# A change to a kernel

A Trainium2 kernel in Tile. Each change is traced through the code before it is run; then its result is given, and at the end why.

## The inputs

From the reference program:

~~~python
D_MODEL = 1024
BATCH = 1
SEQ = 256
DEPTH = 1
GDN_HEAD_K = 128
GDN_HEAD_V = 128
GDN_HEADS = D_MODEL // GDN_HEAD_V
GDN_CONV = 4
GDN_CHUNK = 64
GDN_QK_DIM = GDN_HEADS * GDN_HEAD_K
GDN_V_DIM = GDN_HEADS * GDN_HEAD_V
GDN_CONV_DIM = 2 * GDN_QK_DIM + GDN_V_DIM
ATT_HEAD_DIM = 128
ATT_HEADS = D_MODEL // ATT_HEAD_DIM
ATT_KV_HEADS = 2
ATT_Q_DIM = ATT_HEADS * ATT_HEAD_DIM
ATT_KV_DIM = ATT_KV_HEADS * ATT_HEAD_DIM
IDX_HEADS = 8
IDX_DIM = 64
TOPK_MAX = 256
Q_BLOCK = 128
ROPE_THETA = 500000.0
ROPE_FRACTION = 4
D_FF = 4 * D_MODEL
EPS = 1e-6
IN_SPLITS = (GDN_CONV_DIM, GDN_V_DIM, GDN_HEADS, GDN_HEADS,
             ATT_Q_DIM, ATT_KV_DIM, ATT_KV_DIM,
             IDX_HEADS * IDX_DIM, IDX_DIM, IDX_HEADS,
             D_MODEL, D_MODEL)
IN_PROJ_DIM = (GDN_CONV_DIM + GDN_V_DIM + 2 * GDN_HEADS + ATT_Q_DIM + 2 * ATT_KV_DIM
               + IDX_HEADS * IDX_DIM + IDX_DIM + IDX_HEADS + 2 * D_MODEL)
CHUNK = 64
HEAD_DIM = 64
N_RET_HEADS = 8
def setup_inputs(seed=0):
    out = dict(first_inputs(seed))
    for name, value in second_inputs(seed + 1).items():
        if name != "x":
            out[name + "_2"] = value
    return out
def setup_inputs(seed=0):
    import zlib
    import numpy as np
    out = dict(_drawn_inputs(seed))
    spreads = {}
    factors = {'gdn_norm_g': 7.23,
     'q_norm_g': 8.0,
     'k_norm_g': 8.0,
     'norm_mlp_g': 2.917,
     'g_mix_2': 4.637,
     'g_ret_out_2': 8.0,
     'g_fox_q_2': 8.0,
     'g_fox_k_2': 8.0,
     'g_xattn_2': 8.0,
     'g_mem_2': 8.0,
     'g_xq_2': 8.0,
     'g_xk_2': 8.0,
     'g_ffn_2': 15.438}
    for name, (base, spread) in spreads.items():
        noise = np.random.default_rng([zlib.crc32(name.encode()), seed]).standard_normal(out[name].shape)
        drawn = base * np.exp(spread * noise) if base else spread * noise
        out[name] = __import__('jax').numpy.asarray(drawn.astype(out[name].dtype))
    for name, factor in factors.items():
        out[name] = (out[name] * factor).astype(out[name].dtype)
    return out
~~~

## The kernel

This version passes the check below. Parts that the changes do not touch are left out, as marked.

~~~python
import math
from contextlib import ExitStack
import numpy as np
import concourse.bass as bass
import concourse.tile as tile
from concourse import mybir
F32 = mybir.dt.float32
F32R = mybir.dt.float32r
BF16 = mybir.dt.bfloat16
I32 = mybir.dt.int32
AF = mybir.ActivationFunctionType
OP = mybir.AluOpType
AX = mybir.AxisListType
PSUM = bass.MemoryType.PSUM
DRAM = bass.MemoryType.DRAM
D = 1024
S = 256
EPS = 1e-6
# ... lines 19 to 56 left out
    def rope(theta, rot):
        inv = np.float32(theta) ** (-np.arange(0, rot, 2, dtype=np.float32) / np.float32(rot))
        ang = (np.arange(S, dtype=np.float32)[:, None] * inv[None, :].astype(np.float32)).astype(np.float32)
        co, si = np.cos(ang), np.sin(ang)
        cc = np.concatenate([co, co], 1).reshape(2, 128, rot).transpose(1, 0, 2)
        ss = np.concatenate([-si, si], 1).reshape(2, 128, rot).transpose(1, 0, 2)
        return cc, ss
    for nm, theta, rot in (("a", 500000.0, 32), ("i", 500000.0, 16)):
        cc, ss = rope(theta, rot)
# ... lines 66 to 68 left out
    s_, t_ = np.arange(128)[:, None], np.arange(256)[None, :]
    ok = t_ // 64 >= s_ // 64
    dec = np.exp(lg[None, :, None] * np.abs(t_ - s_)[:, None, :]) * ok[:, None, :] * 64.0 ** -0.5
    cc, ss = rope(10000.0, 64)
    rot = np.concatenate([cc.reshape(128, 128), ss.reshape(128, 128)], 1).astype(np.float32)
    return c, dec.astype(np.float32).reshape(128, 2048), rot
class Kern:
    def __init__(self, tc, aps, dbg=None):
        self.tc, self.nc, self.a, self.dbg = tc, tc.nc, aps, dbg or {}
        self.V, self.S, self.G, self.T = tc.nc.vector, tc.nc.scalar, tc.nc.gpsimd, tc.nc.tensor
    def dump(self, name, ap):
        if name in self.dbg:
            self.nc.sync.dma_start(self.dbg[name], ap)
    def ps(self, shape, tag="ms"):
        return self.psum.tile(shape, F32, name=tag, tag=tag, bufs=BANKS[tag])
    def sm_tile(self, shape, name, bufs=2):
        return self.small.tile(shape, F32, name=name, tag=name, bufs=bufs)
    def rsqrt(self, v, shape, name):
        V = self.V
        y = self.sm_tile(shape, "rs_" + name)
        t = self.sm_tile(shape, "rt_" + name)
        V.tensor_scalar(y.bitcast(I32), v.bitcast(I32), -0.5, 1597463007.0, op0=OP.mult, op1=OP.add)
        for _ in range(3):
            V.tensor_tensor(t, y, y, op=OP.mult)
            V.scalar_tensor_tensor(t, t, -0.5, v, op0=OP.mult, op1=OP.mult)
            V.scalar_tensor_tensor(y, t, 1.5, y, op0=OP.add, op1=OP.mult)
        return y
    def mean_rsqrt(self, ss, n, shape, name, eps=EPS):
        v = self.sm_tile(shape, "rv_" + name)
        self.V.tensor_scalar(v, ss, 1.0 / n, eps, op0=OP.mult, op1=OP.add)
        return self.rsqrt(v, shape, name)
    def log1p(self, u, shape, name):
        V = self.V
# ... lines 102 to 104 left out
        V.tensor_scalar(s2, u, 2.0, None, op0=OP.add)
        V.reciprocal(s2, s2)
        V.tensor_tensor(s, u, s2, op=OP.mult)
        V.tensor_tensor(s2, s, s, op=OP.mult)
        V.tensor_scalar(q, s2, 1.0 / 17.0, None, op0=OP.mult)
        for k in range(7, 0, -1):
            V.scalar_tensor_tensor(q, q, 1.0 / (2 * k + 1), s2, op0=OP.add, op1=OP.mult)
# ... lines 112 to 134 stand in the diff
                    self.mm(pt[t][:, :n], xh[:, k0 + k, ts], h[:, k], k0 + k == 0, False)
                    self.mm(pt[t][:, :n], xl[:, k0 + k, ts], h[:, k], False, False)
            for t in range(2):
                ts = slice(t * 128, t * 128 + 128)
                for k in range(4):
                    self.mm(pt[t][:, :n], xh[:, k0 + k, ts], l[:, k], False, k0 + k == nk - 1)
        for t in range(2):
            evac(t, pt[t][:, :n])
    def dense_ch(self, xT, w, c0, n, evac, tag=("mm", "mm"), halves=False):
        xh, xl = xT
        pc = [self.piece(w[k0 * 128:(k0 + 4) * 128, c0:c0 + n], 4, n) for k0 in (0, 4)]
        if halves:
            pts = [self.ps([128, 2, 256], tag[j // 256]) for j in range(0, n, 256)]
            for i, (h, l) in enumerate(pc):
                for j, pt in enumerate(pts):
                    for m in range(2):
                        cs = slice(j * 256 + m * 128, j * 256 + m * 128 + 128)
# ... lines 152 to 171 left out
    def xT_tiles(self, where=None):
        pool, th, tl = where or (self.act, "hTh", "hTl")
        return (pool.tile([128, 8, 256], F32R, name="xTh", tag=th), pool.tile([128, 8, 256], F32R, name="xTl", tag=tl))
    def transposed(self, src, gcol=None, xT=None, half=None):
        xh, xl = xT = xT or self.xT_tiles()
# ... lines 177 to 192 left out
    def sumsq(self, src, name):
        ss = self.sm_tile([128, 2], "ss_" + name)
        for t in range(2):
            junk = self.tmp.tile([128, 1024], BF16, name="junk", tag=self.jtag, bufs=2 if self.jtag == "pT" else 1)
            self.S.activation(junk, src[:, t], AF.Square, accum_out=ss[:, t:t + 1])
        return ss
    def rope(self, x, cc, ss, nh, half, tag):
        G = self.G
        w = 2 * half
        t1 = self.tmp.tile([128, nh, w], F32, name="rp1", tag=self.rtag or "rp1", bufs=self.nw if self.rtag else 1)
        t2 = self.tmp.tile([128, nh, w], F32, name="rp2", tag=self.rtag or "rp2", bufs=self.nw if self.rtag else 1)
        def b(a):
            return a[:, None, :].to_broadcast([128, nh, a.shape[1]])
        G.tensor_tensor(t2[:, :, :half], x[:, :, half:w], b(ss[:, :half]), op=OP.mult)
        G.tensor_tensor(t2[:, :, half:], x[:, :, :half], b(ss[:, half:w]), op=OP.mult)
        G.tensor_tensor(t1, x[:, :, :w], b(cc), op=OP.mult)
        G.tensor_tensor(x[:, :, :w], t1, t2, op=OP.add)
    @staticmethod
    def bcast(v):
        return bass.AP(tensor=v.tensor, offset=v.offset, ap=[[0, 128], [1, v.shape[0]]])
    def load_x(self, eng):
        x = self.res.tile([128, 2, 1024], F32, name="x", tag="res")
        for t in range(2):
            eng.dma_start(x[:, t], self.a["x"][0, t * 128:t * 128 + 128, :])
        return x
    def mixer1(self, xin):
# ... lines 219 to 229 stand in the diff
        v88 = lambda x: x.rearrange("p a b -> p (a b)")[:, :704].rearrange("p (k n) -> p k n", k=8)
        wk = w.rearrange("(k p) n -> p k n", p=128)
        self.nc.sync.dma_start(v88(raw)[:, :, :16], wk[:, :, 4096:4112])
# ... lines 233 to 246 stand in the diff
        V.tensor_copy(nar, pq[:, :, :88])
        V.tensor_scalar(nar[:, :, 80:88], nar[:, :, 80:88], 8.0 ** -0.5 * 64.0 ** -0.5, None, op0=OP.mult)
        sh = [128, 2, 8]
        b8 = lambda ap: ap[:, None, :].to_broadcast(sh)
        xa = self.sm_tile(sh, "xa")
# ... lines 252 to 257 left out
        S.activation(na, self.r1["a_log"], AF.Exp)
        V.tensor_scalar(na, na, -1.0, None, op0=OP.mult)
        lp = self.log1p(ex[:, :, :8], sh, "g")
        gt = self.sm_tile(sh, "gt")
        V.scalar_tensor_tensor(gt, xa, 0.0, lp, op0=OP.max, op1=OP.add)
        V.tensor_tensor(gt, gt, b8(na), op=OP.mult)
# ... lines 264 to 270 stand in the diff
        V.tensor_copy(gc, pg)
        eg = self.sm_tile([128, 8], "eg")
        S.activation(eg, gc[:, 1], AF.Exp)
        neg = self.sm_tile([128, 8], "neg")
# ... lines 275 to 292 stand in the diff
        cw = self.p["conv_w"]
        ssk = self.sm_tile([128, 2, 8], "ssk")
        ssq = self.sm_tile([128, 2, 8], "ssq")
        st = {}
        def conv(ct, u, ys):
# ... lines 298 to 320 left out
        def chunk(base, which):
            def evac(j, pt):
                for m in range(2):
# ... lines 324 to 328 left out
                    else:
# ... lines 330 to 334 left out
                        for t in range(2):
                            T.transpose(p[:, t, m], y[:, t * 128:t * 128 + 128], self.ident)
                        if m == 1:
                            for t in range(2):
                                o = nv[:, t * 8 + h - 1:t * 8 + h + 1]
                                V.tensor_tensor(o, p[:, t], nk[:, t, h - 1:h + 1, None].to_broadcast([128, 2, 128]),
# ... lines 341 to 413 stand in the diff
                for j in range(4):
                    T.matmul(p[:, j], BT[:, 4 * g + j], TT[:, 4 * g + j], start=True, stop=True)
                V.tensor_tensor(PM[:, 4 * g:4 * g + 4], p, mask[:, None, :].to_broadcast([128, 4, 128]), op=OP.mult)
            for g in range(4):
                sl = slice(4 * g, 4 * g + 4)
                pt_ = self.ps([128, 4, 128], "lv")
                for u in range(4 * g, 4 * g + 4):
                    T.matmul(pt_[:, u - 4 * g], X[:, u], PM[:, u], start=True, stop=True)
                px = self.ps([128, 4, 128], "lv")
                for u in range(4 * g, 4 * g + 4):
                    T.matmul(px[:, u - 4 * g], PM[:, u], X[:, u], start=True, stop=True)
                V.tensor_tensor(TT[:, sl], TT[:, sl], pt_, op=OP.add)
                V.tensor_tensor(X[:, sl], X[:, sl], px, op=OP.add)
        def last(t):
            p = self.ps([128, 8, 64], "lv")
            for h in range(8):
                u = 8 * t + h
                T.matmul(p[64:, h], BT[:64, u, 64:], TT[:64, u, :64], start=True, stop=True)
            pm = PM[:, 8 * t:8 * t + 8, :64]
            V.tensor_copy(pm[64:], p[64:])
            p2 = self.ps([128, 8, 64], "lv")
            for h in range(8):
# ... lines 436 to 457 stand in the diff
                u = 8 * t + 4 * g + j
                T.matmul(p[:, j], X[:, u], nv[:, u], start=True, stop=True)
            V.tensor_tensor(out[:, 4 * g:4 * g + 4], p,
                            cj[:, t, 4 * g:4 * g + 4, None].to_broadcast([128, 4, 128]), op=OP.mult)
        def o_norm(t, g, o):
            hs = slice(4 * g, 4 * g + 4)
            junk = tmp.tile([128, 128], BF16, name="jk", tag="jk1", bufs=1)
            for j in range(4):
                S.activation(junk, o[:, j], AF.Square, accum_out=so[:, t, 4 * g + j:4 * g + j + 1])
            v = self.sm_tile([128, 4], "ov")
            V.tensor_tensor(v, cq[:, t, hs], cq[:, t, hs], op=OP.mult)
            V.tensor_tensor(v, v, so[:, t, hs], op=OP.mult)
# ... lines 470 to 484 stand in the diff
                                dec[:, 4 * g:4 * g + 4, None].to_broadcast([128, 4, 128]), op=OP.mult)
                p = self.ps([128, 4, 128], "lv")
                for j in range(4):
                    h = 4 * g + j
                    T.matmul(p[:, j], ktok[:, h], yd[:, h], start=True, stop=True)
                S.copy(S1[:, 4 * g:4 * g + 4], p)
            for g in range(2):
                p = self.ps([128, 4, 128], "lv")
# ... lines 493 to 503 left out
                p = self.ps([128, 4, 128], "lv")
# ... lines 505 to 508 left out
            for g in range(2):
                hs = slice(4 * g, 4 * g + 4)
                for t in range(2):
                    p = self.ps([128, 4, 128], "lv")
                    for j in range(4):
                        h = 4 * g + j
                        T.matmul(p[:, j], PT[:, 8 * t + h], (y0, y1)[t][:, h], start=True, stop=True)
                    if t:
                        V.tensor_tensor(oo[:, 1, hs], PM[:, hs], p, op=OP.add)
                    else:
                        S.copy(oo[:, 0, hs], p)
# ... lines 520 to 549 stand in the diff
                hs = [(b % 2) + 2 * (per * (b // 2) + j) for j in range(per)]
                p = self.ps([128, per, nk_])
                for j, h in enumerate(hs):
                    o = 64 * (h % 2)
                    T.matmul(p[:, j], iqT[o:o + 64, h // 2, t * 128:t * 128 + 128], iqT[o:o + 64, 4, :nk_],
# ... lines 555 to 568 left out
        av = b1.tile([128, 2, 256], F32, name="av")
        qT = b1.tile([128, 10, 256], F32, name="qT")
        def qk_evac(t, p, h0, n, gname):
            q = tmp.tile([128, 4, 128], F32, name="aq", tag="pre", bufs=2)
            S.copy(q[:, :n].rearrange("p h d -> p (h d)"), p)
            ss = self.sm_tile([128, 4], "aqs")
            junk = tmp.tile([128, 128], BF16, name="jk", tag="jk2", bufs=1)
            for j in range(n):
                S.activation(junk, q[:, j], AF.Square, accum_out=ss[:, j:j + 1])
            rr = self.mean_rsqrt(ss[:, :n], 128, [128, n], f"aq{n}")
            for j in range(n):
                V.scalar_tensor_tensor(q[:, j], q[:, j], rr[:, j:j + 1], self.r1[gname], op0=OP.mult, op1=OP.mult)
            self.rope(q[:, :n], c["acc"].rearrange("p (t r) -> p t r", t=2)[:, t],
                      c["ass"].rearrange("p (t r) -> p t r", t=2)[:, t], n, 16, f"a{n}")
# ... lines 583 to 602 stand in the diff
            js = slice(b * per, b * per + per)
            for j in range(per):
                V.tensor_tensor_reduce(e[:, j], p[:, j], am[t], 1.0, -3e38, op0=OP.add, op1=OP.max,
                                       accum_out=mx[:, b * per + j:b * per + j + 1])
            V.tensor_scalar(mx[:, js], mx[:, js], -sc_, None, op0=OP.mult)
# ... lines 608 to 619 stand in the diff
            V.tensor_copy(pT, pp)
            po = self.ps([128, per, 128])
            for j in range(per):
                kv = (4 * hg + b * per + j) // 4
                for s2 in range(t + 1):
                    T.matmul(po[:, j], pT[:, j * (t + 1) + s2], av[:, s2, kv * 128:kv * 128 + 128], start=s2 == 0,
# ... lines 626 to 673 stand in the diff
    def add_proj(self, xT, w, x, then):
        xh, xl = xT
        acc = [[self.ps([128, 512], g) for g in gs] for gs in (("mm", "mm"), ("mm", "lv"))]
        for i in range(2):
            for ch in range(2):
                sl = slice(ch * 512, ch * 512 + 512)
                h, l = self.piece(w[i * 512:i * 512 + 512, sl], 4, 512)
                for t in range(2):
                    ts = slice(t * 128, t * 128 + 128)
# ... lines 683 to 685 left out
                for t in range(2):
                    ts = slice(t * 128, t * 128 + 128)
# ... lines 688 to 694 left out
        V, S, G, a = self.V, self.S, self.G, self.a
# ... lines 696 to 698 left out
        acc = [[self.ps([128, 512], g) for g in gs] for gs in (("mm", "mm"), ("mm", "lv"))]
# ... lines 700 to 728 left out
        V = self.V
# ... lines 730 to 734 left out
        V.tensor_tensor(self.rm2, self.rm, self.rm, op=OP.mult)
        return self.transposed(mem, self.p["g_mem_2"], self.xT_tiles((self.xm, "mTh", "mTl")))
    def down(self, hid, w, r0, nk, acc, first, last, then=None):
        hh, hl = hid
        for ch in range(2):
# ... lines 740 to 754 left out
    def mixer2(self, x, hT, memT):
        V, S, G, T = self.V, self.S, self.G, self.T
        b2, tmp, c, a = self.b2, self.tmp, self.c, self.a
# ... lines 758 to 760 left out
        V.tensor_tensor(r2, r, r, op=OP.mult)
        dect = b2.tile([128, 8, 256], F32, name="dect", tag="dect")
        self.nc.gpsimd.dma_start(dect.rearrange("p h t -> p (h t)"), a["dec"])
        raw = self.wraw.tile([128, 4, 512], F32, name="raw", tag="raw")
        whi = self.whi.tile([128, 4, 512], F32R, name="whi", tag="whi")
# ... lines 766 to 770 left out
        pn = self.ps([128, 512], "mm")
# ... lines 772 to 777 left out
        pq = self.ps([128, 2, 8])
        for t in range(2):
            T.transpose(pq[:, t], fT[:8, t * 128:t * 128 + 128], self.ident[:8, :8])
        sh = [128, 2, 8]
# ... lines 782 to 788 left out
        V.scalar_tensor_tensor(lf, fx, 0.0, lf, op0=OP.min, op1=OP.subtract)
# ... lines 790 to 802 left out
            def f(t, p):
                q = tmp.tile([128, 8, 64], F32, name="rq", tag="w", bufs=self.nw)
                S.activation(q.rearrange("p h d -> p (h d)"), p, AF.Copy, scale=r[:, t:t + 1])
                self.rope(q, rot[:, 0, t], rot[:, 1, t], 8, 32, "r")
                pa = self.ps([128, 4, 128])
                qf = q.rearrange("p h d -> p (h d)")
                for j in range(4):
                    T.transpose(pa[:, j], qf[:, j * 128:j * 128 + 128], self.ident)
                S.copy(rT[nm][:, :, t * 128:t * 128 + 128], pa)
# ... lines 812 to 828 left out
                p = self.ps([128, 2, 256], "lv")
                p1 = self.ps([128, 2, 128], "lv")
# ... lines 831 to 868 left out
            fT_[nm] = b2.tile([128, 8, 256], F32, name=nm + "T", tag=nm + "T")
# ... lines 870 to 901 left out
                    p = self.ps([128, 2, nk_], "lv")
# ... lines 903 to 940 left out
                q = tmp.tile([128, 2, 256], F32, name="xh", tag="w", bufs=self.nw)
# ... lines 942 to 969 left out
        for ch in range(2):
            self.dense_tok(memT, a["w_xkv_2"], ch * 512, 512, xh_evac(xkT, ch, rm, rm2, "g_xk_2"))
        xT = self.xT_tiles()
# ... lines 973 to 976 left out
        V.tensor_tensor(rx2, rx, rx, op=OP.mult)
        xqT = b2.tile([128, 8, 256], F32, name="xqT", tag="fqT")
        for ch in range(2):
            self.dense_tok(xT, a["w_xq_2"], ch * 512, 512, xh_evac(xqT, ch, rx, rx2, "g_xq_2"))
        for ch in range(2):
# ... lines 982 to 1012 left out
        hT = self.xT_tiles()
# ... lines 1014 to 1016 left out
    def ffn2(self, x, hT):
        V, S, a, c = self.V, self.S, self.a, self.c
        r = self.mean_rsqrt(self.sumsq(x, "x"), D, [128, 2], "x")
        dg = self.tmp.tile([128, 2, 128], F32, name="dgr", tag="dgr", bufs=1)
# ... lines 1021 to 1027 left out
        acc = [[self.ps([128, 512], g) for g in gs] for gs in (("mm", "mm"), ("mm", "lv"))]
# ... lines 1029 to 1045 left out
        def then(ch):
            sl = slice(ch * 512, ch * 512 + 512)
# ... lines 1048 to 1052 left out
        for i, (c0, n) in enumerate(cuts):
# ... lines 1054 to 1056 left out
    def run(self):
        tc, nc, a = self.tc, self.nc, self.a
        with ExitStack() as ctx:
            E = ctx.enter_context
            self.consts = E(tc.tile_pool(name="consts", bufs=1))
# ... lines 1062 to 1072 stand in the diff
            self.p = {k: par[:, lo:hi] for k, (lo, hi) in PARAM.items()}
            self.ident = self.c["ident"]
# ... lines 1075 to 1086 stand in the diff
                self.xm = c23.enter_context(tc.tile_pool(name="xm", bufs=1))
                with ExitStack() as c2:
                    self.tmp = c2.enter_context(tc.tile_pool(name="tmp2", bufs=2))
                    self.jtag = "junk"
                    self.dump("x1", x)
                    hT, memT = self.mlp1(x, hT)
                    self.dump("x2", x)
                with ExitStack() as c3:
                    self.b2 = c3.enter_context(tc.tile_pool(name="b2", bufs=1))
                    self.tmp = c3.enter_context(tc.tile_pool(name="tmp3", bufs=2))
                    row = self.b2.tile([128, ROW2_N], F32, name="row2")
# ... lines 1098 to 1100 left out
                    hT = self.mixer2(x, hT, memT)
            with ExitStack() as c4:
                self.tmp = c4.enter_context(tc.tile_pool(name="tmp4", bufs=2))
# ... lines 1104 to 1111 left out
    par = []
# ... lines 1113 to 1138 left out
~~~

## The check

Each version is built for the chip and then run in the instruction-level simulator with its race detector on. The run must end, and the outputs must be finite and agree with the reference within bounds. A version can fail by a data race, a semaphore race, a deadlock, NaN or inf, wrong values, a read of memory that it has not written, or a refusal by the build. The simulator fills memory that was never written with NaN and refuses most reads of bytes that still belong to an earlier tile. Tile gives a tile its slot at its first write; tiles of one tag take their slots in the order in which the code first writes them, while other ready work may be reordered; a deadlock over slots is found when the kernel is built.

## Change 1, to the kernel above

~~~diff
--- before.py
+++ after.py
@@ -112,23 +112,26 @@
         V.scalar_tensor_tensor(q, q, 1.0, s, op0=OP.add, op1=OP.mult)
         V.tensor_scalar(q, q, 2.0, None, op0=OP.mult)
         return q
-    def piece(self, src, nk, ncols):
+    def piece(self, src, nk, ncols, parts=1):
         raw = self.wraw.tile([128, 4, 512], F32, name="raw", tag="raw")
         hi = self.whi.tile([128, 4, 512], F32R, name="whi", tag="whi")
         lo = self.wlo.tile([128, 4, 512], F32R, name="wlo", tag="wlo")
         r = raw[:, :nk, :ncols]
         h, l = hi[:, :nk, :ncols], lo[:, :nk, :ncols]
-        self.nc.sync.dma_start(r, src.rearrange("(k p) n -> p k n", p=128))
-        self.S.copy(h, r)
-        self.V.tensor_sub(l, r, h.bitcast(F32))
+        v = src.rearrange("(k p) n -> p k n", p=128)
+        for i in range(parts):
+            k = slice(i * nk // parts, (i + 1) * nk // parts)
+            self.nc.sync.dma_start(r[:, k], v[:, k])
+            self.S.copy(h[:, k], r[:, k])
+            self.V.tensor_sub(l[:, k], r[:, k], h[:, k].bitcast(F32))
         return h, l
     def mm(self, out, l, r, start, stop):
         self.T.matmul(out, l, r, start=start, stop=stop, skip_group_check=True)
-    def dense_tok(self, xT, w, c0, n, evac, nk=8):
+    def dense_tok(self, xT, w, c0, n, evac, nk=8, parts=1):
         xh, xl = xT
         pt = [self.ps([128, 512], "mm") for _ in range(2)]
         for k0 in range(0, nk, 4):
-            h, l = self.piece(w[k0 * 128:(k0 + 4) * 128, c0:c0 + n], 4, n)
+            h, l = self.piece(w[k0 * 128:(k0 + 4) * 128, c0:c0 + n], 4, n, parts)
             for t in range(2):
                 ts = slice(t * 128, t * 128 + 128)
                 for k in range(4):
@@ -219,11 +222,32 @@
         V, S, G, T = self.V, self.S, self.G, self.T
         b1, tmp, c, w = self.b1, self.tmp, self.c, self.a["w_in"]
         tri = c["tri"]
-        cs = lambda n: c[n][:, None, :].to_broadcast([128, 4, 128])
-        r = self.mean_rsqrt(self.sumsq(xin, "x"), D, [128, 2], "x")
-        for t in range(2):
-            V.tensor_scalar(xin[:, t], xin[:, t], r[:, t:t + 1], None, op0=OP.mult)
-        hT = self.transposed(xin, self.p["norm_mix_g"])
+        xh, xl = hT = self.xT_tiles()
+        g = self.p["norm_mix_g"]
+        for t in range(2):
+            ts = slice(t * 128, t * 128 + 128)
+            ss = self.sm_tile([128, 1], "ssx")
+            junk = tmp.tile([128, 1024], BF16, name="junk", tag=self.jtag, bufs=2)
+            S.activation(junk, xin[:, t], AF.Square, accum_out=ss)
+            r = self.mean_rsqrt(ss, D, [128, 1], f"x{t}")
+            V.tensor_scalar(xin[:, t], xin[:, t], r, None, op0=OP.mult)
+            for b in range(2):
+                p = self.ps([128, 4, 128])
+                for k in range(4):
+                    T.transpose(p[:, k], xin[:, t, (4 * b + k) * 128:(4 * b + k + 1) * 128], self.ident)
+                for k in range(4):
+                    kt = 4 * b + k
+                    S.activation(xh[:, kt, ts], p[:, k], AF.Copy, scale=g[:, kt:kt + 1])
+                    V.scalar_tensor_tensor(xl[:, kt, ts], p[:, k], g[:, kt:kt + 1], xh[:, kt, ts].bitcast(F32),
+                                           op0=OP.mult, op1=OP.subtract)
+        iqT = b1.tile([128, 5, 256], F32, name="iqT")
+        iqs = []
+        def idx_evac(t, p):
+            iq = tmp.tile([128, 10, 64], F32, name="iq", tag="pre", bufs=2)
+            S.copy(iq[:, :8].rearrange("p h d -> p (h d)"), p)
+            iqs.append(iq)
+        self.dense_tok(hT, w, 5648, 512, idx_evac, parts=2)
+        self.rest()
         raw = self.wraw.tile([128, 4, 512], F32, name="raw", tag="raw")
         whi = self.whi.tile([128, 4, 512], F32R, name="whi", tag="whi")
         wlo = self.wlo.tile([128, 4, 512], F32R, name="wlo", tag="wlo")
@@ -233,14 +257,14 @@
         self.nc.sync.dma_start(v88(raw)[:, :, 16:], wk[:, :, 6160:6232])
         S.copy(v88(whi), v88(raw))
         V.tensor_sub(v88(wlo), v88(raw), v88(whi).bitcast(F32))
-        pn = self.ps([128, 512], "mm")
+        pn = self.ps([128, 512], "lv")
         for k in range(8):
             self.mm(pn[:88, :256], v88(whi)[:, k], hT[0][:, k], k == 0, False)
             self.mm(pn[:88, :256], v88(whi)[:, k], hT[1][:, k], False, False)
             self.mm(pn[:88, :256], v88(wlo)[:, k], hT[0][:, k], False, k == 7)
         nT = tmp.tile([128, 256], F32, name="nT", tag="cacc")
         S.copy(nT[:88], pn[:88, :256])
-        pq = self.ps([128, 2, 128])
+        pq = self.ps([128, 2, 128], "lv")
         for t in range(2):
             T.transpose(pq[:, t, :88], nT[:88, t * 128:t * 128 + 128], self.ident[:88, :88])
         nar = b1.tile([128, 2, 88], F32, name="nar")
@@ -264,7 +288,7 @@
         beta = self.sm_tile(sh, "beta")
         V.tensor_scalar(beta, ex[:, :, 8:], 1.0, None, op0=OP.add)
         V.reciprocal(beta, beta)
-        pg = self.ps([128, 2, 8])
+        pg = self.ps([128, 2, 8], "lv")
         for t in range(2):
             T.matmul(pg[:, t], tri, gt[:, t], start=True, stop=True)
         gc = self.sm_tile(sh, "gc")
@@ -275,18 +299,33 @@
         V.tensor_scalar(neg, eg, -1.0, None, op0=OP.mult)
         W = b1.tile([128, 16, 128], F32, name="W", tag="WX")
         for q in range(4):
-            pb = self.ps([128, 4, 128])
+            pb = self.ps([128, 4, 128], "lv")
             for j in range(4):
-                u = 4 * q + j
-                t, h = divmod(u, 8)
-                T.matmul(pb[:, j], gt[:, t, h:h + 1].to_broadcast([128, 128]), tri, start=True, stop=True)
+                t, h = divmod(4 * q + j, 8)
+                T.transpose(pb[:, j], gc[:, t, h:h + 1].to_broadcast([128, 128]), self.ident)
             for j in range(4):
-                u = 4 * q + j
-                t, h = divmod(u, 8)
-                V.scalar_tensor_tensor(W[:, u], pb[:, j], gc[:, t, h:h + 1], c["cmT"], op0=OP.subtract, op1=OP.min)
+                t, h = divmod(4 * q + j, 8)
+                V.scalar_tensor_tensor(W[:, 4 * q + j], pb[:, j], gc[:, t, h:h + 1], c["cmT"], op0=OP.subtract,
+                                       op1=OP.min)
             S.activation(W[:, 4 * q:4 * q + 4], W[:, 4 * q:4 * q + 4], AF.Exp)
         dec = self.sm_tile([128, 8], "dec")
         V.tensor_copy(dec, W[:, 0:8, 127])
+        def idx_rest(t):
+            iq = iqs[t]
+            V.tensor_copy(iq[:, 8], nar[:, t, 16:80])
+            self.rope(iq[:, :9], c["icc"].rearrange("p (t r) -> p t r", t=2)[:, t],
+                      c["iss"].rearrange("p (t r) -> p t r", t=2)[:, t], 9, 8, "i")
+            G.tensor_copy(iq[:, 9], iq[:, 8])
+            iqf = iq.rearrange("p h d -> p (h d)")
+            pa = self.ps([128, 4, 128])
+            pb = self.ps([128, 128])
+            for j in range(5):
+                o = pa[:, j] if j < 4 else pb
+                T.transpose(o, iqf[:, j * 128:j * 128 + 128], self.ident)
+            S.copy(iqT[:, :4, t * 128:t * 128 + 128], pa)
+            V.tensor_copy(iqT[:, 4, t * 128:t * 128 + 128], pb)
+        for t in range(2):
+            idx_rest(t)
         yt = [b1.tile([128, 8, 2, 128], F32, name=f"yqk{t}", tag=("zg", "yqk1")[t]) for t in range(2)]
         ktok = b1.tile([128, 8, 128], F32, name="ktok")
         nv = b1.tile([128, 16, 128], F32, name="nv", tag="nv")
@@ -341,73 +380,72 @@
                                                 op=OP.mult)
                             st[2] = None
             return evac
-        for ch in (2, 3):
-            self.dense_ch(hT, w, ch * 512, 512, chunk(ch * 4, 0))
-        vk = self.sm_tile(sh, "vk")
-        V.tensor_scalar(vk, ssk, EPS, None, op0=OP.add)
-        rk = self.rsqrt(vk, sh, "k")
-        nk = self.sm_tile(sh, "nk")
-        V.tensor_tensor(nk, vk, rk, op=OP.mult)
-        cj = self.sm_tile(sh, "cj")
-        V.tensor_tensor(cj, rk, rk, op=OP.mult)
-        V.tensor_tensor(cj, cj, beta, op=OP.mult)
-        cn = self.sm_tile(sh, "cn")
-        V.tensor_scalar(cn, cj, -1.0, None, op0=OP.mult)
-        for ch in (0, 1):
-            self.dense_ch(hT, w, ch * 512, 512, chunk(ch * 4, 1))
+        def k_factors():
+            vk = self.sm_tile(sh, "vk")
+            V.tensor_scalar(vk, ssk, EPS, None, op0=OP.add)
+            rk = self.rsqrt(vk, sh, "k")
+            nk = self.sm_tile(sh, "nk")
+            V.tensor_tensor(nk, vk, rk, op=OP.mult)
+            cj = self.sm_tile(sh, "cj")
+            V.tensor_tensor(cj, rk, rk, op=OP.mult)
+            V.tensor_tensor(cj, cj, beta, op=OP.mult)
+            cn = self.sm_tile(sh, "cn")
+            V.tensor_scalar(cn, cj, -1.0, None, op0=OP.mult)
+            return nk, cj, cn
         BT = b1.tile([128, 16, 128], F32, name="BT", tag="BT")
         PT = b1.tile([128, 16, 128], F32, name="PT")
-        for t in range(2):
-            for hp in range(4):
-                p = self.ps([128, 2, 2, 128])
-                for m in range(2):
-                    h = 2 * hp + m
-                    T.matmul(p[:, m], yt[t][:, h, 0], yt[t][:, h], start=True, stop=True)
-                for m in range(2):
-                    u = t * 8 + 2 * hp + m
-                    V.scalar_tensor_tensor(BT[:, u], p[:, m, 0], cn[:, t, 2 * hp + m:2 * hp + m + 1], W[:, u],
-                                           op0=OP.mult, op1=OP.mult)
-                u = t * 8 + 2 * hp
-                V.tensor_tensor(PT[:, u:u + 2], p[:, :, 1], W[:, u:u + 2], op=OP.mult)
+        def products(t, dst, which):
+            for g in range(2):
+                p = self.ps([128, 4, 128], "lv")
+                for m in range(4):
+                    h = 4 * g + m
+                    T.matmul(p[:, m], yt[t][:, h, 0], yt[t][:, h, which], start=True, stop=True)
+                u = t * 8 + 4 * g
+                if which == 0:
+                    for m in range(4):
+                        V.scalar_tensor_tensor(dst[:, u + m], p[:, m], cn[:, t, 4 * g + m:4 * g + m + 1], W[:, u + m],
+                                               op0=OP.mult, op1=OP.mult)
+                else:
+                    V.tensor_tensor(dst[:, u:u + 4], p, W[:, u:u + 4], op=OP.mult)
         bd = c["bd"]
-        dg = tmp.tile([128, 16, 16], F32, name="dg", tag="dg", bufs=1)
-        V.tensor_scalar(dg, BT[:, :, 0:16], bd[:, 0:1], None, op0=OP.mult)
-        for b in range(1, 8):
-            V.scalar_tensor_tensor(dg, BT[:, :, 16 * b:16 * b + 16], bd[:, b:b + 1], dg, op0=OP.mult, op1=OP.add)
-        d1 = self.dram.tile([16, 128, 16], F32, name="d1")
-        d2 = self.dram.tile([2, 16, 128, 16], F32, name="d2")
-        self.nc.gpsimd.dma_start(d1.rearrange("u p i -> p u i"), dg)
-        L = tmp.tile([128, 16, 16], F32, name="L", tag="sco")
-        self.nc.gpsimd.dma_start(L.rearrange("q j i -> q (j i)"),
-                                 d1.rearrange("u p i -> (u p i)").rearrange("(q e) -> q e", q=128))
-        TB = tmp.tile([128, 2, 16, 16], F32, name="TB", tag="tb", bufs=1)
-        sc = tmp.tile([128, 16, 16], F32, name="scr", tag="dg", bufs=1)
-        T0 = TB[:, 0]
-        V.memset(T0.rearrange("q i c -> q (i c)"), 0.0)
-        V.memset(T0.rearrange("q i c -> q (i c)")[:, ::17], 1.0)
-        for i in range(1, 16):
-            V.tensor_tensor(sc[:, :i, :i], T0[:, :i, :i].rearrange("q j c -> q c j"),
-                            L[:, :i, i][:, None, :].to_broadcast([128, i, i]), op=OP.mult)
-            V.tensor_reduce(T0[:, i, :i], sc[:, :i, :i], axis=AX.X, op=OP.add)
-        V.tensor_copy(TB[:, 1], T0.rearrange("q i c -> q c i"))
-        self.nc.gpsimd.dma_start(d2.rearrange("m u p i -> m (u p i)").rearrange("m (q e) -> q m e", q=128),
-                                 TB.rearrange("q m i c -> q m (i c)"))
-        cb = tmp.tile([128, 2, 16, 16], F32, name="cb", tag="tb", bufs=1)
-        for m in range(2):
-            self.nc.gpsimd.dma_start(cb[:, m], d2[m].rearrange("u p i -> p u i"))
-        for ch in (4, 5):
-            self.dense_ch(hT, w, ch * 512, 512, chunk(ch * 4, 2))
-        self.dump("nv", nv)
-        TT = b1.tile([128, 16, 128], F32, name="TT", tag="TT")
-        X = b1.tile([128, 16, 128], F32, name="X", tag="WX")
-        bdb = bd[:, None, :, None].to_broadcast([128, 8, 8, 16])
-        for t in range(2):
-            us = slice(8 * t, 8 * t + 8)
-            V.tensor_tensor(X[:, us].rearrange("p u (b i) -> p u b i", b=8),
-                            cb[:, 1, us][:, :, None, :].to_broadcast([128, 8, 8, 16]), bdb, op=OP.mult)
-            G.tensor_tensor(TT[:, us].rearrange("p u (b i) -> p u b i", b=8),
-                            cb[:, 0, us][:, :, None, :].to_broadcast([128, 8, 8, 16]), bdb, op=OP.mult)
-        PM = b1.tile([128, 16, 128], F32, name="PM", tag="zg")
+        def blocks():
+            dg = tmp.tile([128, 16, 16], F32, name="dg", tag="dg", bufs=1)
+            V.tensor_scalar(dg, BT[:, :, 0:16], bd[:, 0:1], None, op0=OP.mult)
+            for b in range(1, 8):
+                V.scalar_tensor_tensor(dg, BT[:, :, 16 * b:16 * b + 16], bd[:, b:b + 1], dg, op0=OP.mult, op1=OP.add)
+            d1 = self.dram.tile([16, 128, 16], F32, name="d1")
+            d2 = self.dram.tile([2, 16, 128, 16], F32, name="d2")
+            G.dma_start(d1.rearrange("u p i -> p u i"), dg)
+            L = tmp.tile([128, 16, 16], F32, name="L", tag="L", bufs=1)
+            G.dma_start(L.rearrange("q j i -> q (j i)"),
+                        d1.rearrange("u p i -> (u p i)").rearrange("(q e) -> q e", q=128))
+            TB = tmp.tile([128, 2, 16, 16], F32, name="TB", tag="tb", bufs=1)
+            sc = tmp.tile([128, 16, 16], F32, name="scr", tag="dg", bufs=1)
+            T0 = TB[:, 0]
+            V.memset(T0.rearrange("q i c -> q (i c)"), 0.0)
+            V.memset(T0.rearrange("q i c -> q (i c)")[:, ::17], 1.0)
+            for i in range(1, 16):
+                V.tensor_tensor(sc[:, :i, :i], T0[:, :i, :i].rearrange("q j c -> q c j"),
+                                L[:, :i, i][:, None, :].to_broadcast([128, i, i]), op=OP.mult)
+                V.tensor_reduce(T0[:, i, :i], sc[:, :i, :i], axis=AX.X, op=OP.add)
+            V.tensor_copy(TB[:, 1], T0.rearrange("q i c -> q c i"))
+            G.dma_start(d2.rearrange("m u p i -> m (u p i)").rearrange("m (q e) -> q m e", q=128),
+                        TB.rearrange("q m i c -> q m (i c)"))
+            cb = tmp.tile([128, 2, 16, 16], F32, name="cb", tag="tb", bufs=1)
+            for m in range(2):
+                G.dma_start(cb[:, m], d2[m].rearrange("u p i -> p u i"))
+            return cb
+        def expand(cb):
+            TT = b1.tile([128, 16, 128], F32, name="TT", tag="TT")
+            X = b1.tile([128, 16, 128], F32, name="X", tag="WX")
+            bdb = bd[:, None, :, None].to_broadcast([128, 8, 8, 16])
+            for t in range(2):
+                us = slice(8 * t, 8 * t + 8)
+                V.tensor_tensor(X[:, us].rearrange("p u (b i) -> p u b i", b=8),
+                                cb[:, 1, us][:, :, None, :].to_broadcast([128, 8, 8, 16]), bdb, op=OP.mult)
+                G.tensor_tensor(TT[:, us].rearrange("p u (b i) -> p u b i", b=8),
+                                cb[:, 0, us][:, :, None, :].to_broadcast([128, 8, 8, 16]), bdb, op=OP.mult)
+            return TT, X
         def level(mask):
             for g in range(4):
                 p = self.ps([128, 4, 128], "lv")
@@ -436,22 +474,14 @@
                 u = 8 * t + h
                 T.matmul(p2[:64, h], pm[64:, h], X[64:, u, 64:], start=True, stop=True)
             S.copy(X[:64, 8 * t:8 * t + 8, 64:], p2[:64])
-        level(c["e32"])
-        level(c["e64"])
-        for t in range(2):
-            last(t)
-        self.dump("X", X)
-        yy = b1.tile([128, 16, 128], F32, name="yy", tag="TT")
-        ys = b1.tile([128, 16, 128], F32, name="ys", tag="BT")
-        y0, y1, yd, S1 = yy[:, :8], yy[:, 8:], ys[:, :8], ys[:, 8:]
-        cq = self.sm_tile(sh, "cq")
-        V.tensor_scalar(cq, ssq, EPS, None, op0=OP.add)
-        cq = self.rsqrt(cq, sh, "q")
-        V.tensor_scalar(cq, cq, 128.0 ** -0.5, None, op0=OP.mult)
         so = self.sm_tile(sh, "so")
         of = self.sm_tile(sh, "of")
-        gb = self.res.tile([128, 2, 1024], F32, name="gb", tag="res")
-        oo = b1.tile([128, 2, 8, 128], F32, name="oo", tag="nv")
+        def q_factors():
+            cq = self.sm_tile(sh, "cq")
+            V.tensor_scalar(cq, ssq, EPS, None, op0=OP.add)
+            cq = self.rsqrt(cq, sh, "q")
+            V.tensor_scalar(cq, cq, 128.0 ** -0.5, None, op0=OP.mult)
+            return cq
         def solve(t, g, out):
             p = self.ps([128, 4, 128], "lv")
             for j in range(4):
@@ -470,15 +500,11 @@
             V.tensor_scalar(v, v, 1.0 / 128, EPS, op0=OP.mult, op1=OP.add)
             f = self.rsqrt(v, [128, 4], "o")
             V.tensor_tensor(of[:, t, hs], f, cq[:, t, hs], op=OP.mult)
-        def merge(g, zg):
-            sl = slice(g * 512, g * 512 + 512)
-            for t in range(2):
-                for j in range(4):
-                    h = 4 * g + j
-                    z = zg[:, t, h * 128:(h + 1) * 128]
-                    V.scalar_tensor_tensor(z, oo[:, t, h], of[:, t, h:h + 1], z, op0=OP.mult, op1=OP.mult)
-                V.tensor_tensor(zg[:, t, sl], zg[:, t, sl], gb[:, t, sl], op=OP.add)
         def gdn():
+            yy = b1.tile([128, 16, 128], F32, name="yy", tag="TT")
+            ys = b1.tile([128, 16, 128], F32, name="ys", tag="BT")
+            y0, y1, yd, S1 = yy[:, :8], yy[:, 8:], ys[:, :8], ys[:, 8:]
+            oo = b1.tile([128, 2, 8, 128], F32, name="oo", tag="nv")
             for g in range(2):
                 solve(0, g, y0)
                 V.tensor_tensor(yd[:, 4 * g:4 * g + 4], y0[:, 4 * g:4 * g + 4],
@@ -520,30 +546,13 @@
             for g in range(2):
                 for t in range(2):
                     o_norm(t, g, oo[:, t, 4 * g:4 * g + 4])
-        gdn()
-        zg = b1.tile([128, 2, 1024], F32, name="zg", tag="zg")
-        iqT = b1.tile([128, 5, 256], F32, name="iqT")
-        def idx_evac(t, p):
-            iq = tmp.tile([128, 10, 64], F32, name="iq", tag="pre", bufs=2)
-            S.copy(iq[:, :8].rearrange("p h d -> p (h d)"), p)
-            V.tensor_copy(iq[:, 8], nar[:, t, 16:80])
-            self.rope(iq[:, :9], c["icc"].rearrange("p (t r) -> p t r", t=2)[:, t],
-                      c["iss"].rearrange("p (t r) -> p t r", t=2)[:, t], 9, 8, "i")
-            G.tensor_copy(iq[:, 9], iq[:, 8])
-            iqf = iq.rearrange("p h d -> p (h d)")
-            pa = self.ps([128, 4, 128])
-            pb = self.ps([128, 128])
-            for j in range(5):
-                o = pa[:, j] if j < 4 else pb
-                T.transpose(o, iqf[:, j * 128:j * 128 + 128], self.ident)
-            S.copy(iqT[:, :4, t * 128:t * 128 + 128], pa)
-            V.tensor_copy(iqT[:, 4, t * 128:t * 128 + 128], pb)
+            return oo
         am = {}
         def index(t):
             nk_ = 128 * (t + 1)
             per = 512 // nk_
             cm = c["cm2"][:, 256 - nk_:]
-            sco = tmp.tile([128, 256], F32, name="sco", tag="sco")
+            sco = tmp.tile([128, 256], F32, name="sco", tag="sco", bufs=1)
             s_ = sco[:, :nk_]
             V.tensor_copy(s_, cm)
             for b in range(8 // per):
@@ -583,20 +592,22 @@
             pa = self.ps([128, 4, 128])
             for j in range(n):
                 T.transpose(pa[:, j], q[:, j], self.ident)
-            V.tensor_copy(qT[:, h0:h0 + n, t * 128:t * 128 + 128], pa[:, :n])
+            S.copy(qT[:, h0:h0 + n, t * 128:t * 128 + 128], pa[:, :n])
         def kv_evac(t, p):
-            V.tensor_copy(av[:, t], p[:, 256:])
+            S.copy(av[:, t], p[:, 256:])
             qk_evac(t, p[:, :256], 8, 2, "k_norm_g")
+        def aq(ch):
+            self.dense_tok(hT, w, 4112 + 512 * ch, 512, lambda t, p: qk_evac(t, p, 4 * ch, 4, "q_norm_g"))
         sc_ = 128.0 ** -0.5
-        att = {}
+        sa = {}
         def scores(t, hg, b):
             nk_ = 128 * (t + 1)
             per = 512 // nk_
             if b == 0:
-                att[t, hg] = self.sm_tile([128, 4], "amx"), self.sm_tile([128, 4], "asm")
-            mx, sm = att[t, hg]
-            p = self.ps([128, per, nk_], "lv")
-            e = att[t, hg, b] = tmp.tile([128, per, nk_], F32, name="ae", tag="ae", bufs=2)
+                sa[t, hg] = self.sm_tile([128, 4], "amx"), self.sm_tile([128, 4], "asm")
+            mx, sm = sa[t, hg]
+            p = self.ps([128, per, nk_])
+            e = sa[t, hg, b] = tmp.tile([128, per, nk_], F32, name="ae", tag="ae", bufs=2)
             for j in range(per):
                 h = 4 * hg + b * per + j
                 T.matmul(p[:, j], qT[:, h, t * 128:t * 128 + 128], qT[:, 8 + h // 4, :nk_], start=True, stop=True)
@@ -608,12 +619,12 @@
             for j in range(per):
                 i = b * per + j
                 S.activation(e[:, j], e[:, j], AF.Exp, bias=mx[:, i:i + 1], scale=sc_, accum_out=sm[:, i:i + 1])
-        def values(t, hg, b):
+        def values(t, hg, b, att):
             nk_ = 128 * (t + 1)
             per = 512 // nk_
-            mx, sm = att[t, hg]
-            e = att[t, hg, b]
-            pp = self.ps([128, 4, 128], "lv")
+            mx, sm = sa[t, hg]
+            e = sa[t, hg, b]
+            pp = self.ps([128, 4, 128])
             for i in range(4):
                 T.transpose(pp[:, i], e.rearrange("p a b -> p (a b)")[:, i * 128:i * 128 + 128], self.ident)
             pT = tmp.tile([128, 4, 128], F32, name="pT", tag="pT", bufs=2)
@@ -626,48 +637,89 @@
                              stop=s2 == t, skip_group_check=True)
             js = slice(b * per, b * per + per)
             V.reciprocal(sm[:, js], sm[:, js])
-            for j in range(per):
-                i = b * per + j
-                h = 4 * hg + i
-                gs = gb[:, t, h * 128:h * 128 + 128]
-                V.scalar_tensor_tensor(gs, po[:, j], sm[:, i:i + 1], gs, op0=OP.mult, op1=OP.mult)
+            h = 4 * hg + b * per
+            V.tensor_tensor(att[:, t, h * 128:(h + per) * 128].rearrange("p (h d) -> p h d", h=per), po,
+                            sm[:, js, None].to_broadcast([128, per, 128]), op=OP.mult)
+        def dk(ch):
+            self.dense_ch(hT, w, ch * 512, 512, chunk(ch * 4, (1, 0, 2)[ch // 2]))
+        self.dense_tok(hT, w, 5136, 512, kv_evac)
+        dk(2)
+        dk(3)
+        nk, cj, cn = k_factors()
+        for t in range(2):
+            products(t, BT, 0)
+        cb = blocks()
+        aq(0)
+        for t in range(2):
+            index(t)
+        dk(0)
+        aq(1)
+        dk(1)
+        for t in range(2):
+            products(t, PT, 1)
+        cq = q_factors()
+        TT, X = expand(cb)
+        PM = b1.tile([128, 16, 128], F32, name="PM", tag="zg")
+        level(c["e32"])
+        dk(4)
+        dk(5)
+        self.dump("nv", nv)
+        level(c["e64"])
+        for t in range(2):
+            last(t)
+        self.dump("X", X)
+        ga = self.res.tile([128, 2, 1024], F32, name="ga", tag="res")
+        att = self.res.tile([128, 2, 1024], F32, name="att", tag="res")
+        def ga_evac(ch):
+            return lambda t, p: S.copy(ga[:, t, ch * 512:ch * 512 + 512], p)
+        def gb_evac(ch):
+            def f(t, p):
+                s_ = tmp.tile([128, 512], F32, name="sgb", tag="ae", bufs=2)
+                S.activation(s_, p, AF.Sigmoid)
+                a_ = att[:, t, ch * 512:ch * 512 + 512]
+                G.tensor_tensor(a_, a_, s_, op=OP.mult)
+            return f
+        steps = [(t, hg, b) for hg in range(2) for t in range(2) for b in range(t + 1)]
+        def attend(ks):
+            for k in ks:
+                if k == 0:
+                    scores(*steps[0])
+                if k + 1 < len(steps):
+                    scores(*steps[k + 1])
+                values(*steps[k], att)
+        attend(range(3))
+        oo = gdn()
+        attend(range(3, 6))
+        for ch in range(2):
+            self.dense_tok(hT, w, 6232 + 512 * ch, 512, ga_evac(ch))
+        for ch in range(2):
+            self.dense_tok(hT, w, 7256 + 512 * ch, 512, gb_evac(ch))
+        og = b1.tile([128, 2, 1024], F32, name="og", tag="yqk1")
+        for ch in range(2):
+            for t in range(2):
+                gs = ga[:, t, ch * 512:ch * 512 + 512]
+                S.activation(gs, gs, AF.Sigmoid)
+                gs = gs.rearrange("p (h d) -> p h d", h=4)
+                G.tensor_tensor(gs, gs, self.r1["gdn_norm_g"][:, None, :].to_broadcast([128, 4, 128]), op=OP.mult)
+                for j in range(4):
+                    h = 4 * ch + j
+                    V.scalar_tensor_tensor(og[:, t, h * 128:h * 128 + 128], oo[:, t, h], of[:, t, h:h + 1], gs[:, j],
+                                           op0=OP.mult, op1=OP.mult)
+        mg = b1.tile([128, 2, 1024], F32, name="mg", tag="zg")
         def z_evac(ch):
             def f(t, p):
-                S.activation(zg[:, t, ch * 512:ch * 512 + 512], p, AF.Silu)
-                z = zg[:, t, ch * 512:ch * 512 + 512].rearrange("p (h d) -> p h d", h=4)
-                G.tensor_tensor(z, z, self.r1["gdn_norm_g"][:, None, :].to_broadcast([128, 4, 128]), op=OP.mult)
+                sl = slice(ch * 512, ch * 512 + 512)
+                s_ = tmp.tile([128, 512], F32, name="sz", tag="ae", bufs=2)
+                S.activation(s_, p, AF.Silu)
+                V.tensor_tensor(s_, s_, og[:, t, sl], op=OP.mult)
+                V.tensor_tensor(mg[:, t, sl], s_, att[:, t, sl], op=OP.add)
             return f
-        def ga_evac(ch):
-            def f(t, p):
-                s_ = tmp.tile([128, 512], F32, name="sga", tag="ae", bufs=2)
-                S.activation(s_, p, AF.Sigmoid)
-                z = zg[:, t, ch * 512:ch * 512 + 512]
-                G.tensor_tensor(z, z, s_, op=OP.mult)
-            return f
-        def gb_evac(ch):
-            return lambda t, p: S.activation(gb[:, t, ch * 512:ch * 512 + 512], p, AF.Sigmoid)
-        self.dense_tok(hT, w, 5648, 512, idx_evac)
-        for t in range(2):
-            index(t)
-        self.dense_tok(hT, w, 5136, 512, kv_evac)
-        for ch in range(2):
-            self.dense_tok(hT, w, 4112 + 512 * ch, 512, lambda t, p, ch=ch: qk_evac(t, p, 4 * ch, 4, "q_norm_g"))
-        for ch in range(2):
-            self.dense_tok(hT, w, 7256 + 512 * ch, 512, gb_evac(ch))
-        steps = [(t, hg, b) for hg in range(2) for t in range(2) for b in range(t + 1)]
-        scores(*steps[0])
-        for k, st_ in enumerate(steps):
-            if k + 1 < len(steps):
-                scores(*steps[k + 1])
-            values(*st_)
         mT = self.xT_tiles((b1, "WX", "TT"))
         for ch in range(2):
             self.dense_tok(hT, w, 3072 + 512 * ch, 512, z_evac(ch))
-            self.dense_tok(hT, w, 6232 + 512 * ch, 512, ga_evac(ch))
-            merge(ch, zg)
-            self.transposed(zg, None, mT, ch)
-        self.dump("merged", zg)
-        x1 = self.load_x(self.nc.gpsimd)
+            self.transposed(mg, None, mT, ch)
+        self.dump("merged", mg)
+        x1 = self.load_x(G)
         hT = self.xT_tiles()
         self.add_proj(mT, self.a["w_out"], x1, lambda h: self.transposed(x1, self.p["norm_mlp_g"], hT, h))
         return x1, hT
@@ -1062,11 +1114,11 @@
             self.small = E(tc.tile_pool(name="small", bufs=2))
             self.psum = E(tc.tile_pool(name="psum", bufs=4, space=PSUM))
             self.dram = E(tc.tile_pool(name="dram", bufs=1, space=DRAM))
-            self.wraw = E(tc.tile_pool(name="wraw", bufs=4))
+            self.wraw = E(tc.tile_pool(name="wraw", bufs=3))
             self.whi = E(tc.tile_pool(name="whi", bufs=2))
             self.wlo = E(tc.tile_pool(name="wlo", bufs=2))
             self.act = E(tc.tile_pool(name="act", bufs=1))
-            self.res = E(tc.tile_pool(name="res", bufs=1))
+            self.res = E(tc.tile_pool(name="res", bufs=2))
             cst = self.consts.tile([128, CONST_N], F32, name="cst")
             par = self.consts.tile([128, PARAM_N], F32, name="par")
             self.c = {k: cst[:, lo:hi] for k, (lo, hi) in CONST.items()}
@@ -1075,12 +1127,17 @@
             with ExitStack() as c1:
                 self.b1 = c1.enter_context(tc.tile_pool(name="b1", bufs=1))
                 self.tmp = c1.enter_context(tc.tile_pool(name="tmp1", bufs=2))
-                xin = self.load_x(nc.scalar)
-                nc.scalar.dma_start(cst, a["cst"])
-                nc.scalar.dma_start(par, a["par"])
+                xin = self.res.tile([128, 2, 1024], F32, name="x", tag="res")
+                nc.sync.dma_start(xin[:, 0], a["x"][0, :128, :])
+                nc.sync.dma_start(cst[:, :128], a["cst"][:, :128])
+                nc.sync.dma_start(par, a["par"])
+                nc.sync.dma_start(xin[:, 1], a["x"][0, 128:, :])
                 row = self.b1.tile([128, ROW1_N], F32, name="row1")
-                nc.scalar.dma_start(row, self.bcast(a["row1"]))
                 self.r1 = {k: row[:, lo:hi] for k, (lo, hi) in ROW1.items()}
+                def rest():
+                    nc.sync.dma_start(row, self.bcast(a["row1"]))
+                    nc.sync.dma_start(cst[:, 128:], a["cst"][:, 128:])
+                self.rest = rest
                 self.rtag, self.jtag = None, "pT"
                 x, hT = self.mixer1(xin)
             with ExitStack() as c23:
~~~

### Trace

1. The hunks in order.
 - `piece`/`dense_tok`: `parts` splits the load, copy and subtraction of tags raw/whi/wlo by k.
 - Start of `mixer1`: per-half norm, inline transposes into `xh`/`xl` (PSUM "ms"), the first `dense_tok` at column 5648, then `self.rest()`.
 - `pn`, `pq`, `pg`, `pb` move to "lv"; `pb` becomes a transpose of `gc`; `idx_rest` is new.
 - Middle: `k_factors`, `products`, `blocks`, `expand` become functions; `L` gets tag "L" and `sco` gets bufs=1.
 - `gdn` makes `yy`, `ys`, `oo`; `scores`/`values` move to "ms" and write `att`.
 - End of `mixer1`: new order; `ga` and `att` in "res", `og` in "yqk1", `mg` in "zg".
 - `run`: wraw 4 to 3, res 1 to 2, input DMAs reordered and split.

2. `piece` with parts=2, nk=4: i=0 gives 0:2, i=1 gives 2:4, so all of `r`, `h`, `l` is written before the matmuls read `h[:, k]`. With parts=1 the slice is 0:4. Closed.

3. Which constants are read before `rest()` runs? `rest` loads `row` and `cst[:, 128:]`. Before it come `self.ident`, `norm_mix_g` from `par`, and `xin`. `tri = c["tri"]` only takes a view. `par` is loaded whole and both halves of `xin` are loaded. The identity needs 128 columns and `cst[:, :128]` is loaded; its offset in CONST is left out. The first printed reads of `tri`, `cmT`, `a_log`, `icc` and `bd` all follow `self.rest()`. No printed read comes early.

4. Norm, t=0: `ss` is written by `accum_out`, `r` is [128,1], then `xin[:, 0]` is scaled. For b=0,1 and k=0..3, kt runs 0..7 and `xh[:, kt, ts]` covers eight blocks by 128 columns; t=1 covers the other 128. The `scalar_tensor_tensor` has one PSUM tensor, one SBUF tensor and a [P,1] scalar, within the single-PSUM-input rule of the Trainium skill (PSUM page). ScalarE on `p[:, 1]` and VectorE on `p[:, 0]` touch one bank, but one tile, so Tile serializes the pair.

5. Does the `gc` transpose match the old matmul? Old: row i, column s is the sum over k of gt[k]·tri[k,s]. `pg` with `tri` as stationary gives gc[s] as the same sum. The transpose of `gc[:, t, h:h+1]` broadcast along the free axis puts gc[s] in every row. The source is SBUF fp32, the output PSUM fp32, and `V.tensor_copy(gc, pg)` precedes it. Equal.

6. Tag "pre" holds two `iq` tiles from `idx_evac` until `idx_rest`. Could another "pre" tile stand between and block? The printed code between is the narrow-column load, `nar`, gates and W, and makes no "pre" tile. Both `iq` tiles get columns :8 by S, 8 by V, 9 by G, before the five transposes. The slots are free for `aq` afterwards. `nar[:, t, 16:80]` is written before `idx_rest`. Closed.

7. Tag "zg": `yt[0]`, `PM`, `mg`. `PM` is first written in `level(c["e32"])`, after `products(t, PT, 1)`, the last printed read of `yt[0]`. `mg` comes after `gdn`, whose printed read `PM[:, hs]` ends there. "WX": W, X, mT high; `products` and `dec` finish reading W before `expand` writes X. "TT": TT, yy, mT low. "BT": BT, ys. "nv": nv, oo. Each later tile's first write follows the earlier tile's printed reads. "yqk1": `og` is written after `gdn` and all products.

8. Key order: `dk(2)`, `dk(3)` map to which=0, `dk(0)`, `dk(1)` to 1, `dk(4)`, `dk(5)` to 2. `ssk` is complete before `k_factors`; `nk` is bound before the which=2 evacuation reads it, and that evacuation is the one that multiplies by `nk`. `products(t, BT, 0)` uses k only, ready after `dk(3)`. For g=1, m=3, t=1: u+m = 15, the last slot. `ssq` is full before `q_factors`.

9. `blocks`: "tb" with one slot holds TB then cb; cb is written from d2, which is written from TB. "dg" holds dg then sc; dg's DMA reader does not depend on sc. `sco` now has one slot for `index(0)` and `index(1)`. That is safe if `am[t]` is a tile of its own, and blocks if `am[t]` is `sco` itself. The lines that set `am` are left out, so this stays unresolved and is not charged.

10. Attention slots. `steps` = (0,0,0),(1,0,0),(1,0,1),(0,1,0),(1,1,0),(1,1,1). `attend(range(3))` runs scores 0,1, values 0, scores 2, values 1, scores 3, values 2. "ae" with two slots: step 2 takes step 0's, step 3 takes step 1's. During `gdn` only step 3 remains live, and printed `gdn` lines use no "ae". `attend(range(3, 6))` starts with scores 4, in step 2's slot. "amx"/"asm" pairs: step 3 takes (0,0)'s, free after values 0; step 4 takes (1,0)'s, free after values 2. In "ms", `p`, `pp` and `po` are each drained by VectorE before the next is needed. No cycle.

11. `values` writes `att` for h to h+per: t=0 covers four heads per hg, t=1 two per b, so all 2×1024 columns are filled. `po` is the only PSUM input. `G.tensor_tensor(a_, a_, s_)` is SBUF only, as GpSimd requires (the Trainium skill, PSUM page).

12. "res", two slots: xin, att, ga, x1 by first write. att takes the second; ga takes xin's, dead since the transposes. x1 follows the last reads of ga (`og`) and att (`mg`). Tile orders x1's DMA behind the release of the tile whose slot it takes.

13. Result: old was oo·of·silu(z)·g·sig(ga) + sig(gb)·po/sum. New `og` = oo·of·sig(ga)·g, `mg` = silu(z)·og + att·sig(gb). Identical, and `ga` is complete before its Sigmoid.

14. Space: wraw loses 4·512·4 = 8192 bytes, res gains 2·1024·4 = 8192. L plus sco is 1+1 KiB against 2 before. Seven new small tags (ssx and the rv/rs/rt pairs) at two 32-byte slots add 448 bytes; the total cannot be formed. With wraw at three, raw is freed after the subtraction, and whi/wlo at two already limit the pieces held. The `rest` DMAs sit on the sync queue behind only two raw loads, so no raw load ahead of them waits for a slot.

15. No fault is found in the printed lines. The riskiest new accesses are the late constant load, closed by `self.rest()` standing before the first printed use beyond `ident`, and `sco` with bufs=1, which rests on lines left out. The forecast is a pass.

Verdict before the run: it passes the check (chance of passing: 80 in 100).

### Result

The version passed the check.

## Why change 1 passed

A near version deadlocked:

~~~text
DeadlockException: Deadlock detected!
Tile whi_2690 (needed by I-2693, InstTensorCopy from kernel.py::125) is waiting for a slot of tag 'whi' (without tag= or offset=, a tile's tag is its name) of pool 'whi' (bufs=2); all of that tag's slots are held by whi_2626, whi_2656.
Tile ga_2216 (needed by I-2621, InstTensorCopy from kernel.py::674) is waiting for a slot of tag 'res' of pool 'res' (bufs=1); all of that tag's slots are held by att_2217.
Tile mm_2624 (needed by I-2639, InstMatmult from kernel.py::129) is waiting for a slot of tag 'mm' (without tag= or offset=, a tile's tag is its name) of pool 'psum' (bufs=3); all of that tag's slots are held by mm_2559, mm_2560, mm_2623.
[cut]
~~~

From that version to this one:

~~~diff
--- before.py
+++ after.py
@@ -1115,9 +1115,9 @@
             self.psum = E(tc.tile_pool(name="psum", bufs=4, space=PSUM))
             self.dram = E(tc.tile_pool(name="dram", bufs=1, space=DRAM))
-            self.wraw = E(tc.tile_pool(name="wraw", bufs=4))
+            self.wraw = E(tc.tile_pool(name="wraw", bufs=3))
             self.whi = E(tc.tile_pool(name="whi", bufs=2))
             self.wlo = E(tc.tile_pool(name="wlo", bufs=2))
             self.act = E(tc.tile_pool(name="act", bufs=1))
-            self.res = E(tc.tile_pool(name="res", bufs=1))
+            self.res = E(tc.tile_pool(name="res", bufs=2))
             cst = self.consts.tile([128, CONST_N], F32, name="cst")
             par = self.consts.tile([128, PARAM_N], F32, name="par")
~~~

The place most likely to break is tag "res", where `att` and `ga` are live together. `values` writes `att` before `ga_evac` first writes `ga`. The last printed read of `att` is in `V.tensor_tensor(mg[:, t, sl], s_, att[:, t, sl], op=OP.add)`, whose `s_` was multiplied by `og`; `og` is built from `ga` through `gs`. So `att` cannot be released before `ga` is written.

The line that keeps this right is `self.res = E(tc.tile_pool(name="res", bufs=2))`: `ga` gets a slot beside `att`, since `xin` is dead by then.

With `bufs=1` the near version reports `ga_2216` waiting for the slot held by `att_2217`, which closes the cycle. The waits for `mm_2624` and `whi_2690` likely follow from it, as undrained projections keep banks and weight pieces.

The rule comes from the stated Tile behaviour and the message: a tile gets its slot at its first write, so `att` held it although `ga` was created earlier.

The earlier kernel needed one slot because `x`, `gb` and `x1` were live in turn. The change from 4 to 3 in `wraw` frees the 8192 bytes that `res` adds; no run with 4 and 2 together is shown, so whether they fit stays open.

On a chip. No chip run of this version is shown, and a pass in the simulator leaves that open.

The trace in hindsight. Step 12 decided it: two slots, with `att` in the second and `ga` in the one `xin` leaves. It did not say that one slot would cycle, and step 15 named other accesses as riskiest.

Step 14 is false in "behind only two raw loads": two pieces with `parts=2` issue four raw loads, and the `xin`, `cst` and `par` loads also stand ahead. Its conclusion holds, since the four loads fill two raw tiles of three slots.

Step 9 rested on left-out lines for `am`; the pass settles that `sco` with one slot does not block. The pass also settles that the total in step 14, which could not be formed, fits, and that no constant of step 3 was read before it was loaded.

To carry over. When a change makes two tiles of one tag live at once, follow the last read of the one written first: if it depends on the write of the other, the tag needs a slot for each, whatever the order of the `tile()` calls.
